# A change to a kernel

A Trainium2 kernel in raw Bass. Each change is traced through the code before it is run; then its result is given, and at the end why.

## The inputs

From the reference program:

~~~python
D_MODEL = 1024
BATCH = 1
SEQ = 256
DEPTH = 1
DEC_BATCH = 8
DEC_SEQ = 4
PAST_LEN = 2048
PAGE_SIZE = 128
POOL_WINDOWS = (2, 4, 8, 16)
POOL_GROUPS = len(POOL_WINDOWS)
POOL_GROUP_DIM = 128
POOL_DIM = POOL_GROUPS * POOL_GROUP_DIM
POOL_BUF = max(POOL_WINDOWS) - 1
N_HEADS = 8
HEAD_DK = 128
HEAD_DV = 128
QK_DIM = N_HEADS * HEAD_DK
V_DIM = N_HEADS * HEAD_DV
CONV_WIDTH = 4
CONV_DIM = 2 * QK_DIM + V_DIM
DELTA_CHUNK = 64
N_GROUPS = 4
EXPERTS_PER_GROUP = 8
N_EXPERTS = N_GROUPS * EXPERTS_PER_GROUP
TOP_K = 2
D_EXPERT = 256
IN_DIM = POOL_DIM + CONV_DIM + 2 * N_HEADS + V_DIM + 2 * D_MODEL
SPLITS = [int(s) for s in np.cumsum([POOL_DIM, CONV_DIM, N_HEADS, N_HEADS, V_DIM, D_MODEL])]
EPS = 1e-6
kernel_name = 'hybrid_pool_gdn_hmoe_step'
_drawn_inputs = setup_inputs
def setup_inputs(seed: int = 0) -> dict:
    key = jax.random.key(seed)
    ks = jax.random.split(key, 28)
    f32 = jnp.float32
    L = DEPTH
    def nrm(k, shape, scale):
        return jax.random.normal(k, shape, f32) * scale
    dt = jax.random.uniform(ks[11], (L, N_HEADS), f32, 0.001, 0.1)
    return {
        'x_prompt': nrm(ks[0], (BATCH, SEQ, D_MODEL), 1.0),
        'x_sample': nrm(ks[1], (DEC_BATCH, DEC_SEQ, D_MODEL), 1.0),
        'cache_pool': nrm(ks[2], (L, DEC_BATCH, POOL_BUF, POOL_DIM), 1.0),
        'cache_conv': nrm(ks[3], (L, DEC_BATCH, CONV_WIDTH - 1, CONV_DIM), 1.0),
        'state_delta': nrm(ks[4], (L, DEC_BATCH, N_HEADS, HEAD_DK, HEAD_DV), 0.3),
        'norm1_w': 1.0 + nrm(ks[5], (L, D_MODEL), 0.02),
        'w_in': nrm(ks[6], (L, D_MODEL, IN_DIM), D_MODEL ** -0.5),
        'w_pool': nrm(ks[7], (L, POOL_GROUPS, POOL_GROUP_DIM, POOL_GROUP_DIM), POOL_GROUP_DIM ** -0.5),
        'pool_scale': 1.0 + nrm(ks[8], (L, POOL_DIM), 0.1),
        'w_conv': nrm(ks[9], (L, CONV_WIDTH, CONV_DIM), CONV_WIDTH ** -0.5),
        'a_log': jnp.log(jax.random.uniform(ks[10], (L, N_HEADS), f32, 1.0, 16.0)),
        'dt_bias': jnp.log(jnp.expm1(dt)),
        'o_norm_w': 1.0 + nrm(ks[12], (L, HEAD_DV), 0.02),
        'w_branch_pool': nrm(ks[13], (L, POOL_DIM, D_MODEL), POOL_DIM ** -0.5),
        'w_branch_delta': nrm(ks[14], (L, V_DIM, D_MODEL), V_DIM ** -0.5),
        'w_out': nrm(ks[15], (L, D_MODEL, D_MODEL), D_MODEL ** -0.5),
        'norm2_w': 1.0 + nrm(ks[16], (L, D_MODEL), 0.02),
        'w_router_group': nrm(ks[17], (L, D_MODEL, N_GROUPS), D_MODEL ** -0.5),
        'b_router_group': nrm(ks[18], (L, N_GROUPS), 0.01),
        'w_router_expert': nrm(ks[19], (L, D_MODEL, N_GROUPS, EXPERTS_PER_GROUP), D_MODEL ** -0.5),
        'b_router_expert': nrm(ks[20], (L, N_GROUPS, EXPERTS_PER_GROUP), 0.01),
        'w_gate': nrm(ks[21], (L, N_EXPERTS, D_MODEL, D_EXPERT), D_MODEL ** -0.5),
        'w_up': nrm(ks[22], (L, N_EXPERTS, D_MODEL, D_EXPERT), D_MODEL ** -0.5),
        'w_down': nrm(ks[23], (L, N_EXPERTS, D_EXPERT, D_MODEL), D_EXPERT ** -0.5),
        'final_norm_w': 1.0 + nrm(ks[24], (D_MODEL,), 0.02),
    }
def setup_inputs(seed=0):
    import zlib
    import numpy as np
    out = dict(_drawn_inputs(seed))
    spreads = {}
    factors = {'b_router_expert': 5.374, 'final_norm_w': 2.856}
    for name, (base, spread) in spreads.items():
        noise = np.random.default_rng([zlib.crc32(name.encode()), seed]).standard_normal(out[name].shape)
        drawn = base * np.exp(spread * noise) if base else spread * noise
        out[name] = __import__('jax').numpy.asarray(drawn.astype(out[name].dtype))
    for name, factor in factors.items():
        out[name] = (out[name] * factor).astype(out[name].dtype)
    return out
~~~

## The kernel

This version passes the check below. Parts that the changes do not touch are left out, as marked.

~~~python
from contextlib import ExitStack
import concourse.bass as bass
from concourse import mybir
F32 = mybir.dt.float32
I32 = mybir.dt.int32
U32 = mybir.dt.uint32
ALU = mybir.AluOpType
ACT = mybir.ActivationFunctionType
AX = mybir.AxisListType
P = 128
D = 1024
KD = D // P
TP = 256
BD, TD = 8, 4
TS = BD * TD
T = TP + TS
TILES = [P, P, TS]
NT = len(TILES)
H = 8
DK = 128
NG = 4
PBUF = 15
CW = 4
NQKV = 3 * H
# ... lines 25 to 39 left out
EPS = 1e-6
SLOT = 8 * 256
RA = 6
# ... lines 43 to 48 left out
ARENA = 50560
CE = CW - 1 + TP
EW = CE + BD * (CW - 1 + TD)
PE0 = PBUF + TP
# ... lines 53 to 55 left out
RAWN = EW - RAWC
LEAD_GATES = 9
Z_AHEAD = 2
LATE_GATES = range(N_GATE + LEAD_GATES, N_PROJ)
# ... lines 60 to 68 stand in the diff
EVEN_GATES, ODD_GATES = (8, 9, 11, 12), (2, 3, 4, 5)
UPS, DOWNS = (13, 14, 15, 6), (7, 10, 0, 1)
N_SLOTS = 16
WO_STEPS = [(2, None)] + [(t, j) for t in range(2) for j in range(WO_ITEMS)]
LAST_STEP = len(WO_STEPS) - 1
ORDER = (2, 0, 1)
LOGIT_BANK, RANK_BANK = {2: 6, 0: 7, 1: 6}, {2: 6, 0: 7, 1: 7}
ROW_BANK = (5, 6, 7, 2)
PIECES = [(0, 0), (1, 0), (0, 1), (1, 1), (2, None)]
NY = len(PIECES)
PEEL = 2
FIRST_TURNS, TURN = 1 + NT + 2, 1 + 2 + 1 + NT
def hybrid_step(nc, x_prompt, x_sample, cache_pool, cache_conv, state_delta, norm1_w, w_in, w_pool,
# ... lines 82 to 84 left out
                new_delta_prompt, new_pool_sample, new_conv_sample, new_delta_sample):
    x_rows = [x_prompt[0, 0:P, :], x_prompt[0, P:TP, :], x_sample.rearrange("b t d -> (b t) d")]
    y_rows = [y_prompt[0, 0:P, :], y_prompt[0, P:TP, :], y_sample.rearrange("b t d -> (b t) d")]
    def dram(name, shape, dt=F32):
        return nc.dram_tensor(name, shape, dt, kind="Internal").ap()
# ... lines 90 to 96 left out
    with ExitStack() as ctx:
        def sb(name, shape, dt=F32):
# ... lines 99 to 101 left out
        ps = [ctx.enter_context(nc.psum_tensor(f"ps{i}", [P, 512], F32)) for i in range(8)]
        arena = sb("arena", [P, ARENA])
# ... lines 104 to 113 left out
        X = low.take(2 * H * P)
        XT = low.take(2 * H * P).rearrange("p (g i) -> p g i", i=P)
        aqT = low.take(2 * H * P).rearrange("p (g i) -> p g i", i=P)
# ... lines 117 to 123 left out
        St = X[:, 2 * 4 * P:2 * H * P].rearrange("p (h v) -> p h v", h=H)
# ... lines 125 to 128 left out
        qkvT = high.take(NQKV * T).rearrange("p (c t) -> p c t", c=NQKV)
        zT = high.take(H * T).rearrange("p (c t) -> p c t", c=H)
        gT = high.take(2 * KD * T).rearrange("p (c t) -> p c t", c=2 * KD)
        xt = gT.rearrange("p c t -> p (c t)")[:, 0:NT * D].rearrange("p (n d) -> p n d", n=NT)
        work0 = high.at
# ... lines 134 to 140 left out
        at = T * 9 + 4 * 32
# ... lines 142 to 150 left out
        oTok = hT.rearrange("p k t -> p (k t)")[:, 0:2 * D].rearrange("p (n d) -> p n d", n=2)
        ypT = high.take(NG * T).rearrange("p (g t) -> p g t", g=NG)
        cT = rows_d.rearrange("p r h i -> p (r h i)")[:, 0:NQKV * BD * (CW - 1)].rearrange("p (c r) -> p c r", c=NQKV)
        pcT = rbd_room[:, 0:NG * BD * PBUF].rearrange("p (c r) -> p c r", c=NG)
        RB = high.take(3 * TP).rearrange("p (r t) -> p r t", r=3)
# ... lines 156 to 159 left out
        smallT = high.take(P)
# ... lines 161 to 166 left out
        rb_room = RB.rearrange("p r t -> p (r t)")
        rb_room4 = arena[:, small_at - P - TP - 3 * TP:small_at - P]
        wpool = rb_room[:, P:P + NG * P].rearrange("p (g d) -> p g d", g=NG)
        wab = rb_room[:, P + NG * P:P + NG * P + KD * 2 * H].rearrange("p (k n) -> p k n", k=KD)
        wk = Cut(work0)
        Xd = wk.take(256)
        And = wk.take(256)
        prod = wk.take(256)
        room = wk.take(3 * H * TS)
        rbd = room[0:TS].rearrange("p (g r j i) -> p g r j i", g=SET, r=3, j=2)
        def quads(v):
            return v.rearrange("p (j e) -> p j e", j=2)
        Rq, oq, tmpq = [quads(room[:, 2 * P * i:2 * P * i + 2 * P]) for i in range(3)]
        Dq, aqq, Nq, tq, IAq, N2q, TTq = [quads(wk.take(2 * TS)) for _ in range(7)]
        kq, vnq = quads(wk.take(2 * P)), quads(wk.take(2 * P))
        vx = rb_room4.rearrange("p (b e) -> p b e", b=BD)
        zb = X.rearrange("p (g r n) -> p g r n", g=SET, r=2)
        zb_at = RA * SLOT + 2 * H * P
        assert wk.at <= work1, (wk.at, work1)
        eye4_16 = eye4[:, 0:2 * H]
        def by_tile(v, n):
            return v.rearrange("p (g c) -> p g c", c=n)
        Xc, Yt = by_tile(X[:, 0:2 * H * TILE], TILE), by_tile(X[:, 6 * H * TILE:8 * H * TILE], TILE)
# ... lines 190 to 200 stand in the diff
            n = 1
            for d in dims:
                n *= d
            v = sc[:, scat[0]:scat[0] + n]
# ... lines 205 to 209 left out
        ss1, rs1 = scal(NT), scal(NT)
        ab = scal(NT, 2 * H)
        beta, g_ = scal(NT, H), scal(NT, H)
        t1, t2, t3, t4 = scal(NT, H), scal(NT, H), scal(NT, H), scal(NT, H)
        Gc, Gl = scal(NT, H), scal(NT, H)
        rqk = scal(NT, 2 * H)
        rq, rk = rqk[:, :, 0:H], rqk[:, :, H:2 * H]
        brk, nber, kds, eGl = scal(NT, H), scal(NT, H), scal(NT, H), scal(NT, H)
        nGc = scal(NT, H)
# ... lines 219 to 222 left out
        oss, orr = scal(NT, H), scal(NT, H)
# ... lines 224 to 275 left out
        state = [v if i < 2 else (v.rearrange("p r h i -> p (r h i)") if i == 2 else v).rearrange("p (b v) -> p b v", b=BD)
# ... lines 277 to 298 left out
        S = Sems()
# ... lines 300 to 316 left out
        def _(sp):
            for n in ORDER:
                sp.dma_start(xt[0:TILES[n], n, :], x_rows[n]).then_inc(X_IN[n], 16)
            sp.dma_start(wab, w_in[0, :, AB_C:Z_C].rearrange("(k p) n -> p k n", p=P)).then_inc(S["misc_in"], 16)
            def diagonal_blocks():
                sp.wait_ge(S["prep_done"], H)
                sp.dma_start(a_image, AT.rearrange("p g i -> p (g i)")).then_inc(S["diag"], 16)
                sp.wait_ge(S["diag"], 16 * 2)
# ... lines 325 to 327 left out
                sp.wait_ge(S["sub_done"], 1)
                for m in range(8):
                    to = x_image[16 * m:16 * m + 16, :].rearrange("i (g c) -> g i c", c=TILE)
                    sp.dma_start(to[:, :, 16 * (m % 2):16 * (m % 2) + 16],
                                 Xd[16 * m:16 * m + 16, :].rearrange("g (i c) -> g i c", i=16)).then_inc(S["diag"], 16)
                sp.wait_ge(S["diag"], 16 * 18)
                sp.wait_ge(S["sd_pe"], 2)
                sp.dma_start(X[:, 0:2 * H * TILE], x_image).then_inc(S["diag"], 16)
            for i in range(A_ITEMS):
                if i >= RA:
                    s, v = item_read(i - RA)
                    sp.wait_ge(s, v)
                to = slots[i % RA]
# ... lines 341 to 351 left out
                sp.dma_start(to.rearrange("p (k n) -> p k n", n=src.shape[2]), src).then_inc(ring_in[i % RA], 16)
                if i == RA + 15:
                    sp.wait_ge(S["memsets"], 1)
                    sp.dma_start(x_image, X[:, 0:2 * H * TILE]).then_inc(S["diag"], 16)
                if i == DIAG_AT:
                    diagonal_blocks()
            def part_load(w, table, e, s):
                src = table[0, e] if isinstance(e, int) else table[0, bass.ds(e, 1)].rearrange("e a b -> (e a) b")
                a = src.shape[0] // P
                sp.dma_start(slots[s].rearrange("p (a n) -> p a n", a=a),
                             src.rearrange("(p a) n -> p a n", a=a)).then_inc(ring_in[s], 16)
            def gates(q, first, u):
                sp.wait_ge(S["m_gate"], q - 1)
                for e, s in enumerate(ODD_GATES if u else EVEN_GATES):
                    part_load(q, w_gate, first + e, s)
            def ups_downs(q, first):
                sp.wait_ge(S["m_up"], q)
                for e, s in enumerate(UPS):
                    part_load(q, w_up, first + e, s)
# ... lines 371 to 377 stand in the diff
            sp.wait_ge(S["bd_dve"], KD)
            for e, s in enumerate(UPS):
                part_load(0, w_up, e, s)
            for e, s in enumerate(DOWNS):
                if s == 7:
                    sp.wait_ge(S["out_dma"], 32)
                if s < RA:
                    held, v = item_read(max(i for i in range(A_ITEMS) if i % RA == s))
                    sp.wait_ge(held, v)
                part_load(0, w_down, e, s)
            for e, s in enumerate(ODD_GATES):
                held, v = item_read(max(i for i in range(A_ITEMS) if i % RA == s))
                sp.wait_ge(held, v)
# ... lines 391 to 398 left out
            sp.wait_ge(S["route"], 1)
            end = sp.value_load(more_i[0:1, 0:1], min_val=0, max_val=MORE_MAX) + QUADS // 2
# ... lines 401 to 403 left out
            for n in range(2):
                sp.wait_ge(S["fin_y"], 1 + n)
                sp.dma_start(y_rows[n], x2[:, n, :]).then_inc(S["yout"], 16)
            sp.wait_ge(S["fin_y"], 3)
            for j in range(4):
                sp.dma_start(y_rows[2][:, 256 * j:256 * j + 256], x2s[TS * j:TS * j + TS, :]).then_inc(S["yout"], 16)
            sp.wait_ge(S["yout"], 16 * 6)
        @block.gpsimd
        def _(pool):
            chain = [0]
            def link(ins):
                chain[0] += 1
                ins.then_inc(S["pool_chain"], 1)
                pool.wait_ge(S["pool_chain"], chain[0])
# ... lines 418 to 493 left out
            def spread(v, m, n):
                return v.unsqueeze(2).to_broadcast([m, v.shape[1], n])
            pool.wait_ge(S["conv"], NQKV)
            pool.wait_ge(S["wp_pe"], NG)
            def row_masks():
                for i, v in enumerate((g_, brk, rqk[:, :, 0:H])):
                    mask = U4[:, :] if i == 0 else ident[0:TS, 0:TS]
                    by_set = v[0:TS, 2, :].rearrange("p (j g) -> p g j", g=SET)
                    nc.gpsimd.tensor_tensor(rbd[:, :, i], mask.unsqueeze(1).unsqueeze(1).to_broadcast([TS, SET, 2, TS]),
                                            by_set.unsqueeze(3).to_broadcast([TS, SET, 2, TS]), ALU.mult).then_inc(S["decrb"], 1)
            def own_columns(j):
                for g in range(SET):
                    for i, c in enumerate((SET * j + g, H + SET * j + g)):
                        at = zb_at + (2 * g + i) * BD * TS
                        to = arena[:, at:at + BD * (TS + TD)].rearrange("p (b n) -> p b n", b=BD)[:, :, 0:TD]
# ... lines 509 to 512 left out
            for h in range(H):
# ... lines 514 to 524 left out
                if h == 2:
                    nc.gpsimd.memset(XT, 0.0).then_inc(S["memsets"], 1)
# ... lines 527 to 531 left out
            for h in range(H):
                nc.gpsimd.tensor_tensor(state[h], state[h], eGd[:, h, :].unsqueeze(2).to_broadcast([P, BD, P]),
                                        ALU.mult).then_inc(S["sd_mul"], 1)
            pool.wait_ge(S["sd_out"], 16 * H)
            fill(strU[:, :], P, [[1, P]], -1, -1, ALU.is_ge)
            link(nc.gpsimd.iota(column_no[:, :], pattern=[[1, P]], base=0, channel_multiplier=0,
                                allow_small_or_imprecise_dtypes=True))
            link(nc.gpsimd.memset(same_tok[:, :], 0.0))
            for shift in range(-P + TS, P, TS):
                link(nc.gpsimd.affine_select(out=same_tok[:, :], in_=same_tok[:, :], compare_op=ALU.not_equal, fill=1.0,
# ... lines 542 to 548 stand in the diff
                pool.wait_ge(S["wo_dve"], n + 1)
                if t == 2:
                    for g in range(4):
                        own = slice(TS * g, TS * g + TS)
                        ins = nc.gpsimd.tensor_tensor(x2d[own, :, own], x2s[own, :].rearrange("p (q k) -> p k q", k=KD),
                                                      n2bs[own, :].rearrange("p (q k) -> p k q", k=KD), ALU.mult)
# ... lines 555 to 558 left out
                else:
                    cols = slice(256 * j, 256 * j + 256)
# ... lines 561 to 563 left out
            for k in range(4):
                v = cf[:, :, k:k + 1] if k < 2 else w12[:, :, k - 2:k - 1]
                for t, m in enumerate(TILES):
# ... lines 567 to 570 left out
        def _(act):
            chain = [0]
            def link(ins):
                chain[0] += 1
                ins.then_inc(S["act_chain"], 1)
                act.wait_ge(S["act_chain"], chain[0])
# ... lines 577 to 584 left out
            def load_states(j):
                for h in range(SET * j, SET * j + SET):
                    act.dma_start(state[h], state_delta[0, :, h].rearrange("b k v -> k b v")).then_inc(S[f"s_in{j}"], 16)
            act.wait_ge(S["xn"], 1)
            nc.scalar.activation(t4[:, 0, 0:1], t4[:, 0, 0:1], ACT.Sqrt)
            def x_square(t):
                m = TILES[t]
                act.wait_ge(X_IN[t], 16)
                nc.scalar.activation(stage[0:m, D * t:D * t + D], xt[0:m, t, :], ACT.Square,
                                     accum_out=ss1[0:m, t:t + 1]).then_inc(S["sq_sum"], 1)
            def x_root(t):
                act.wait_ge(S["mean_sq"], ORDER.index(t) + 1)
                nc.scalar.activation(rs1[0:TILES[t], t:t + 1], rs1[0:TILES[t], t:t + 1], ACT.Sqrt).then_inc(S["root"], 1)
# ... lines 598 to 690 left out
            def pool_rows(g):
                act.wait_ge(S["wp_pe"], g + 1)
                nc.scalar.activation(ypT[:, g, :], ps[7][:, 0:T], ACT.Copy,
                                     scale=smallT[:, 104 + g:105 + g]).then_inc(S["wp_ev"], 1)
# ... lines 695 to 698 left out
            nc.scalar.activation(stage[0:PBUF, 0:512], ps[2][0:PBUF, :], ACT.Copy).then_inc(S["newp_ev"], 1)
            nc.scalar.activation(stage[0:TS, 512:1024], ps[6][0:TS, :], ACT.Copy).then_inc(S["newp_ev"], 1)
# ... lines 701 to 725 left out
            def inner_copies():
                act.wait_ge(S["merge"], 1)
                act.wait_ge(S["memsets"], 4)
                for i in range(2):
                    own = slice(TILE * i, TILE * i + TILE)
                    nc.scalar.activation(X64[own, :, own], Xc[own], ACT.Copy).then_inc(S["xt_ev"], 1)
            def y_middle():
                act.wait_ge(S["y_pe"], 2)
                for i in (3, 1):
                    own = slice(TILE * i, TILE * i + TILE)
                    nc.scalar.activation(flat(Yt[own]), ps[2][own, :], ACT.Copy).then_inc(S["y_ev"], 1)
            def y_outer():
                act.wait_ge(S["y_pe"], 3)
                nc.scalar.activation(flat(Y64[:, 0:H]), ps[2][HALF:P, :], ACT.Copy).then_inc(S["y_ev"], 1)
            def outer_back():
                act.wait_ge(S["xx_pe"], 3)
                nc.scalar.activation(XT[0:HALF, 0:H, HALF:P], by_tile(ps[3][0:HALF, :], HALF), ACT.Copy,
                                     scale=-1.0).then_inc(S["merge"], 1)
            for i, chained in enumerate((None, inner_copies, y_middle, None, y_outer, outer_back, None)):
                if i != 1 and chained:
                    chained()
                evac(LATE_GATES[i])
                if i == 1:
# ... lines 749 to 787 stand in the diff
                act.dma_start(x2s[TS * j:TS * j + TS, :], x_rows[2][:, 256 * j:256 * j + 256]).then_inc(S["x_in"], 16)
            def norm_rows(full_to, packed_to, w, done):
                act.dma_start(full_to, w.partition_broadcast(P)).then_inc(S[done], 16)
                for j in range(4):
# ... lines 792 to 794 left out
            def step_square(n):
# ... lines 796 to 798 left out
                nc.scalar.activation(xgT_room[:, 256 * (n % 8):256 * (n % 8) + 256], src, ACT.Square,
                                     accum_out=oss[:, t, 0 if t == 2 else j:(0 if t == 2 else j) + 1]).then_inc(S["wo_sq"], 1)
            def flip_evac(n):
                t, j = WO_STEPS[n]
                act.wait_ge(S["h2_t"], n + 1)
                if t == 2:
                    nc.scalar.activation(h2T[:, :, TP:T].rearrange("p (g c) t -> p c g t", c=2),
                                         ps[2][:, 0:256].rearrange("p (c g t) -> p c g t", c=2, g=4), ACT.Copy).then_inc(S["h2_ev"], 1)
                else:
                    nc.scalar.activation(h2T[:, 2 * j:2 * j + 2, P * t:P * t + P],
                                         ps[2 + n % 2][:, 0:256].rearrange("p (c t) -> p c t", c=2), ACT.Copy).then_inc(S["h2_ev"], 1)
            def root(t):
                act.wait_ge(S["z_dve"], 2 * ORDER.index(t) + 1)
                nc.scalar.activation(rs1[:, t:t + 1], rs1[:, t:t + 1], ACT.Sqrt).then_inc(S["z_root"], 1)
            def scale_rows(t):
# ... lines 814 to 817 left out
                nc.scalar.activation(v, v, ACT.Copy, scale=rs1[:, t:t + 1]).then_inc(S["xp"], 1)
# ... lines 819 to 841 left out
            def rows_in(q, u):
                act.wait_ge(S["m_g1"], q + 1)
                wait_from(S["m_up"], q - 1)
                nc.scalar.activation(xgT[u][:, 4:8, :].rearrange("p k t -> p (k t)"), ps[1][:, :],
                                     ACT.Copy).then_inc(S["m_xg1"], 1)
# ... lines 847 to 873 left out
            for j, (t, half) in enumerate(PIECES):
# ... lines 875 to 877 left out
                to = lead[:, t:t + 1] if half == 0 else tail_sq[:, t:t + 1]
                nc.scalar.activation(dn[:, 0:n] if t == 2 else xgT_room[:, n * j:n * j + n], src, ACT.Square,
                                     accum_out=to).then_inc(S["wo_sq"], 1)
# ... lines 881 to 886 left out
        def _(pe):
            mm = nc.tensor.matmul
            def flip(out, in_, m):
                return nc.tensor.transpose(out, in_, ident[0:m, 0:m])
# ... lines 891 to 924 left out
            def squares(j):
# ... lines 926 to 1018 left out
            QUAD = [slice(TS * g, TS * g + TS) for g in range(SET)]
# ... lines 1020 to 1078 left out
            TILES_AT = [slice(TILE * i, TILE * i + TILE) for i in range(4)]
# ... lines 1080 to 1082 left out
            def state_unit(u):
# ... lines 1084 to 1089 left out
                for i in range(2):
                    own = QUAD[2 * p + i]
# ... lines 1092 to 1112 left out
            def middle_y(k):
                if k == BESIDE:
                    pe.wait_ge(S["merge"], 1)
# ... lines 1116 to 1121 left out
            def middle_xx(k):
                if k == BESIDE:
                    pe.wait_ge(S["y_ev"], 3)
                    pe.wait_ge(S["merge"], 5)
                for g in share(k):
                    for a, b_ in ((0, 1), (2, 3)):
                        own = TILES_AT[b_]
                        mm(ps[4][TILES_AT[a], TILE * g:TILE * g + TILE], Yt[own, g, :], XT[own, g, own], start=True, stop=True)
                    own = TILES_AT[1]
                    last = mm(ps[3][own, TILE * g:TILE * g + TILE], XT[own, g, own], Yt[own, g, :], start=True, stop=True)
                if k == KD - 1:
                    last.then_inc(S["xx_pe"], 1)
            def outer_y(k):
                if k == BESIDE:
                    pe.wait_ge(S["merge"], 6)
# ... lines 1137 to 1142 left out
            def outer_xx(k):
                if k == BESIDE:
                    pe.wait_ge(S["merge"], 8)
                    pe.wait_ge(S["y_ev"], N_YEV)
                for g in share(k):
                    last = mm(ps[3 + g // H][0:HALF, HALF * (g % H):HALF * (g % H) + HALF], Y64[:, g, :], XT[HALF:P, g, HALF:P],
                              start=True, stop=True)
                if k == KD - 1:
                    last.then_inc(S["xx_pe"], 1)
            for i, chained in enumerate((inner_y, inner_xx, middle_y, middle_xx, outer_y, outer_xx, None)):
                proj(LATE_GATES[i], chained)
# ... lines 1154 to 1192 stand in the diff
                item = IN_ITEMS + d // 4
# ... lines 1194 to 1231 stand in the diff
                    ring_wait(item)
                if d >= 2:
                    pe.wait_ge(S["bd_dve"], d - 1)
                w = slots[item % RA].rearrange("p (k n) -> p k n", k=KD)
                for k in range(KD):
                    last = mm(ps[2 + d % 2][:, 0:T], w[:, k, P * (d % 2):P * (d % 2) + P], zT[:, k, :],
# ... lines 1238 to 1242 left out
            def wo_half(n, ks):
                t, j = WO_STEPS[n]
                bank = ps[4 + n % 2]
                for k in ks:
                    if t == 2:
                        for q in range(WO_ITEMS):
                            w = slots[(A_ITEMS - WO_ITEMS + q) % RA].rearrange("p (k n) -> p k n", k=KD)
                            last = mm(bank[TS * q:TS * q + TS, 0:256], merged[:, k, TP:T], w[:, k, :],
# ... lines 1251 to 1278 left out
            def step_rank(t, earlier, own):
                bank = ps[RANK_BANK[t]]
# ... lines 1281 to 1380 left out
            def quad_products(i, u, final=False):
# ... lines 1382 to 1415 left out
                for j, (t, half) in enumerate(PIECES):
                    bank = ps[4 if (NY * u + j) % 2 else 7]
# ... lines 1418 to 1441 left out
        def _(dve):
            V = nc.vector
            chain = [0]
            def link(ins):
                chain[0] += 1
                ins.then_inc(S["dve_chain"], 1)
                dve.wait_ge(S["dve_chain"], chain[0])
# ... lines 1449 to 1451 left out
            def spread(v, m, n):
                return v.unsqueeze(2).to_broadcast([m, v.shape[1], n])
# ... lines 1454 to 1457 left out
                V.tensor_scalar(rs1[0:m, t:t + 1], ss1[0:m, t:t + 1], 1.0 / D, EPS, ALU.mult, ALU.add).then_inc(S["mean_sq"], 1)
# ... lines 1459 to 1499 left out
            for n in range(NQKV):
# ... lines 1501 to 1545 left out
                if n == N_V + 3:
                    dve.wait_ge(S["ssd"], 5)
                    for t, m in enumerate(TILES):
                        by_head = ps[7][0:m, P * t:P * t + P].rearrange("p (g c) -> p c g", g=4)
# ... lines 1550 to 1556 left out
                if n == N_V + 5:
# ... lines 1558 to 1569 left out
                    for g in range(SET):
                        own = slice(TS * g, TS * g + TS)
# ... lines 1572 to 1663 left out
                    V.tensor_tensor(v, v, ps[6 + i][:, :], ALU.add).then_inc(S["sdn_dve"], 1)
# ... lines 1665 to 1696 left out
            def inner_merge():
# ... lines 1698 to 1702 left out
                V.tensor_tensor(Xc, Xc, by_tile(ps[4][:, :], TILE), ALU.subtract).then_inc(S["merge"], 1)
                dve.wait_ge(S["memsets"], 4)
                dve.wait_ge(S["merge"], 1)
                for i in (3, 1, 2, 0):
                    own = slice(TILE * i, TILE * i + TILE)
                    V.transpose(XT[own, :, own], Xc[own]).then_inc(S["merge"], 1)
            def negated(to, src):
                V.tensor_scalar(to, src, -1.0, None, ALU.mult).then_inc(S["merge"], 1)
            def middle_merge():
                dve.wait_ge(S["xx_pe"], 2)
                negated(X64[TILE:HALF, :, 0:TILE], by_tile(ps[3][TILE:HALF, :], TILE))
                for i in (2, 0):
                    own = slice(TILE * i, TILE * i + TILE)
                    negated(XT[own, :, TILE * i + TILE:TILE * i + 2 * TILE], by_tile(ps[4][own, :], TILE))
            def outer_merge():
# ... lines 1718 to 1721 left out
                negated(XT[0:HALF, H:2 * H, HALF:P], by_tile(ps[4][0:HALF, :], HALF))
# ... lines 1723 to 1725 left out
            state_adds(2)
            middle_merge()
            state_adds(3)
            spread_v(1)
# ... lines 1730 to 1783 stand in the diff
                V.tensor_tensor(merged[:, d, :], gT[:, d, :], gT[:, KD + d, :], ALU.add).then_inc(S["bd_dve"], 1)
            dve.wait_ge(S["cols"], 1)
            V.tensor_tensor(wr[:, :, :], wr[:, :, :], spread(smallT[:, 109:117], P, RW), ALU.mult).then_inc(S["bd_dve"], 1)
            dve.wait_ge(S["x_in"], 16 * (1 + 6))
# ... lines 1788 to 1792 left out
            def row_scale(t):
                if t == 2:
                    dve.wait_ge(S["ssq_pe"], 1)
                    V.tensor_scalar(rs1[:, 2:3], ps[7][:, 0:1], 1.0 / D, EPS, ALU.mult, ALU.add).then_inc(S["z_dve"], 1)
                else:
                    dve.wait_ge(S["wo_sq"], 4 * t + 5)
                    V.tensor_scalar(rs1[:, t:t + 1], oss[:, t, WO_ITEMS - 1:WO_ITEMS], lead[:, t:t + 1], 1.0 / D, ALU.add,
                                    ALU.mult).then_inc(S["z_dve"], 1)
                dve.wait_ge(S["z_root"], ORDER.index(t) + 1)
                V.reciprocal(rs1[:, t:t + 1], rs1[:, t:t + 1]).then_inc(S["z_dve"], 1)
# ... lines 1803 to 1896 left out
            def quad_acts(i, u, final=False):
# ... lines 1898 to 1914 left out
                for j, (t, half) in enumerate(PIECES):
                    bank = ps[4 if (NY * u + j) % 2 else 7]
# ... lines 1917 to 1974 left out
    for i, shape in enumerate(_OUTS):
# ... lines 1976 to 1979 left out
~~~

## The check

Each version is built for the chip and then run in the instruction-level simulator with its race detector on. The run must end, and the outputs must be finite and agree with the reference within bounds. A version can fail by a data race, a semaphore race, a deadlock, NaN or inf, wrong values, a read of memory that it has not written, or a refusal by the build. The simulator fills memory that was never written with NaN and refuses most reads of bytes that still belong to an earlier tile.

## Change 1, to the kernel above

~~~diff
--- before.py
+++ after.py
@@ -60,9 +60,9 @@
 TILE, HALF = 32, P // 2
 BESIDE = 2
 N_MERGE, N_YEV = 10, 5
-BP_AT = {2 * d + 2: d for d in range(KD)}
-OSQ = [n + 3 for n in range(2 * H)]
-SQUARES = 2 * H + 2
+GROUPS = [(c, hg) for c in range(2) for hg in range(2)]
+N_Y = len(GROUPS) + 1
+BP_BANK = [1 if d < 4 else d % 2 for d in range(KD)]
 SET = 4
 UNITS = [(j, p, half) for j in range(2) for p in range(2) for half in range(2)]
 DIAG_AT = (N_GATE + 2) // 2 + RA - 1
@@ -190,11 +190,8 @@
         half = by_tile(X[:, 2 * H * TILE:6 * H * TILE], HALF)
         X64, Y64 = half[0:HALF], half[HALF:P]
         XTc = by_tile(arena[:, work0 + 256:work0 + 256 + 2 * H * TILE], TILE)
-        rbf = RB.rearrange("p r t -> p (r t)")
-        R = [rbf[:, 0:P], rbf[:, P:2 * P]]
-        vn = [rbf[:, 2 * P:3 * P], rbf[:, 3 * P:4 * P]]
-        kd = [rbf[:, 4 * P:5 * P], rbf[:, 5 * P:6 * P]]
-        osq = [prod[:, 0:P], prod[:, P:2 * P]]
+        R4, vn4 = rb_room4[:, 0:4 * P], rb_room4[:, 4 * P:8 * P]
+        kd4 = arena[:, work0 + 256:work0 + 256 + 4 * P]
         sc = sb("sc", [P, 768])
         scat = [0]
         def scal(*dims):
@@ -371,7 +368,7 @@
                 sp.wait_ge(S["m_dn1"], q)
                 for e, s in enumerate(DOWNS):
                     part_load(q, w_down, first + e, s)
-            sp.wait_ge(S["y_done"], 6)
+            sp.wait_ge(S["y_done"], N_Y)
             sp.wait_ge(S["sd_out"], 16 * H)
             for e, s in enumerate(EVEN_GATES):
                 part_load(0, w_gate, e, s)
@@ -542,7 +539,7 @@
                                              base=shift, pattern=[[-1, P]], channel_multiplier=1))
             link(nc.gpsimd.memset(wr[:, :, NGR:8], 0.0))
             nc.gpsimd.memset(rb_[:, NGR:8], LOW).then_inc(S["cols"], 1)
-            pool.wait_ge(S["y_done"], 6)
+            pool.wait_ge(S["y_done"], N_Y)
             link(nc.gpsimd.memset(x2d, 0.0))
             pool.wait_ge(S["nb_in"], 16 * 5)
             for n, (t, j) in enumerate(WO_STEPS):
@@ -749,39 +746,36 @@
                     chained()
             def scan_vn(n):
                 act.wait_ge(S["vn_pe"], n + 1)
-                if n >= 2:
-                    act.wait_ge(S["s_pe"], n - 1)
-                nc.scalar.activation(vn[n % 2], ps[4][:, 0:P], ACT.Copy).then_inc(S["vn_ev"], 1)
-            squares = [0]
-            def o_square(src, t, h):
-                n = squares[0]
-                squares[0] += 1
-                if n >= 2:
-                    act.wait_ge(S["osq"], n - 1)
-                nc.scalar.activation(osq[n % 2], src, ACT.Square, scale=1.0 if t == 2 else rqk[:, t, h:h + 1],
-                                     accum_out=oss[:, t, h:h + 1]).then_inc(S["osq"], 1)
-            def scan_o(n):
-                c, h = divmod(n, H)
-                act.wait_ge(S["o_pe"], n + 1)
-                src = ps[5][:, 0:P]
-                nc.scalar.activation(oTok[:, c, h * P:(h + 1) * P], src, ACT.Copy, scale=rqk[:, c, h:h + 1])
-                o_square(src, c, h)
+                nc.scalar.activation(vn4, ps[3][:, :], ACT.Copy).then_inc(S["vn_ev"], 1)
+            def o_squares(n):
+                c, hg = GROUPS[n]
+                for i in range(SET):
+                    h = SET * hg + i
+                    act.wait_ge(S["o_pe"], SET * n + i + 1)
+                    nc.scalar.activation(oTok[:, c, h * P:(h + 1) * P], ps[4][:, P * i:P * i + P], ACT.Square,
+                                         scale=rqk[:, c, h:h + 1], accum_out=oss[:, c, h:h + 1]).then_inc(S["osq"], 1)
+            def o_root(n, v):
+                act.wait_ge(S["o_mean"], n + 1)
+                nc.scalar.activation(v, v, ACT.Sqrt).then_inc(S["o_root"], 1)
+            def store_states(heads):
+                for h in heads:
+                    act.wait_ge(S["sdn_dve"], 4 * (h // 2) + 4)
+                    act.dma_start(new_delta_sample[0, :, h].rearrange("b k v -> k b v"), state[h]).then_inc(S["sd_out"], 16)
+            nc.scalar.activation(t4[:, 0, 0:1], t4[:, 0, 0:1], ACT.Sqrt)
             act.wait_ge(S["decdve"], 9)
             for j in range(2):
-                o_square(oq[:, j], 2, j)
-            for n in range(2 * H + 1):
-                if n < 2 * H:
-                    scan_vn(n)
-                if n >= 1:
-                    scan_o(n - 1)
-                if n < H:
-                    act.wait_ge(S["sdn_dve"], 4 * (n // 2) + 4)
-                    act.dma_start(new_delta_sample[0, :, n].rearrange("b k v -> k b v"), state[n]).then_inc(S["sd_out"], 16)
-            act.wait_ge(S["s_ev"], 2 * H)
+                nc.scalar.activation(tmpq[:, j], oq[:, j], ACT.Square, accum_out=oss[:, 2, j:j + 1]).then_inc(S["osq"], 1)
+            for n, (c, hg) in enumerate(GROUPS):
+                scan_vn(n)
+                if n == 0:
+                    o_root(0, orr[:, 2, 0:2])
+                o_squares(n)
+                o_root(n + 1, orr[:, c, SET * hg:SET * hg + SET])
+                if n < 2:
+                    store_states(range(SET * n, SET * n + SET))
+            act.wait_ge(S["s_ev"], len(GROUPS))
             act.dma_start(new_delta_prompt[0, 0].rearrange("h k v -> k h v"), St).then_inc(S["out_dma"], 16)
-            act.wait_ge(S["mean_sq"], NT + 1)
-            nc.scalar.activation(orr, orr, ACT.Sqrt).then_inc(S["root"], 1)
-            act.wait_ge(S["y_done"], 6)
+            act.wait_ge(S["y_done"], N_Y)
             for n in range(2):
                 act.dma_start(x2[:, n, :], x_rows[n]).then_inc(S["x_in"], 16)
             for j in range(4):
@@ -1154,39 +1148,61 @@
                 state_unit(i)
             state_unit(len(UNITS) - 1)
             def scan_a(n):
-                c, h = divmod(n, H)
-                if n >= 2:
-                    pe.wait_ge(S["kd_done"], n - 1)
-                if n == 1:
-                    pe.wait_ge(S["merge"], N_MERGE)
-                bank = ps[2 + n % 2]
-                flip(bank[:, 0:P], qkvT[:, 2 * H + h, P * c:P * c + P], P)
-                last = flip(bank[:, P:2 * P], qkvT[:, H + h, P * c:P * c + P], P)
+                c, hg = GROUPS[n]
+                heads = list(enumerate(range(SET * hg, SET * hg + SET)))
+                pe.wait_ge(S["R_done"], n)
+                for i, h in heads:
+                    last = flip(ps[2][:, P * i:P * i + P], qkvT[:, 2 * H + h, P * c:P * c + P], P)
+                last.then_inc(S["v_pe"], 1)
+                pe.wait_ge(S["kd_done"], n)
+                for i, h in heads:
+                    last = flip(ps[5][:, P * i:P * i + P], qkvT[:, H + h, P * c:P * c + P], P)
+                last.then_inc(S["k_pe"], 1)
                 if c == 1:
-                    pe.wait_ge(S["s_ev"], h + 1)
-                    last = mm(bank[:, 2 * P:3 * P], qkvT[:, H + h, P:TP], St[:, h, :], start=True, stop=True)
-                last.then_inc(S["vt_pe"], 1)
+                    pe.wait_ge(S["s_ev"], hg + 1)
+                    for i, h in heads:
+                        last = mm(ps[0][:, P * i:P * i + P], qkvT[:, H + h, P:TP], St[:, h, :], start=True, stop=True)
+                    last.then_inc(S["ks_pe"], 1)
             def scan_b(n):
-                c, h = divmod(n, H)
+                c, hg = GROUPS[n]
                 pe.wait_ge(S["R_done"], n + 1)
+                pe.wait_ge(S["vn_ev"], n)
                 if n == 0:
                     pe.wait_ge(S["merge"], N_MERGE)
-                if n >= 1:
-                    pe.wait_ge(S["vn_ev"], n)
-                mm(ps[4][:, 0:P], XT[:, 2 * h + c, :], R[n % 2], start=True, stop=True).then_inc(S["vn_pe"], 1)
+                for i in range(SET):
+                    last = mm(ps[3][:, P * i:P * i + P], XT[:, 2 * (SET * hg + i) + c, :], R4[:, P * i:P * i + P], start=True, stop=True)
+                last.then_inc(S["vn_pe"], 1)
             def scan_c(n):
-                c, h = divmod(n, H)
+                c, hg = GROUPS[n]
                 pe.wait_ge(S["vn_ev"], n + 1)
+                pe.wait_ge(S["on"], n + 1 if n else 0)
+                for i in range(SET):
+                    h = SET * hg + i
+                    o = ps[4][:, P * i:P * i + P]
+                    if c == 1:
+                        mm(o, qkvT[:, h, P:TP], St[:, h, :], start=True, stop=False)
+                    mm(o, aqT[:, 2 * h + c, :], vn4[:, P * i:P * i + P], start=(c == 0), stop=True).then_inc(S["o_pe"], 1)
                 pe.wait_ge(S["kd_done"], n + 1)
-                if n >= 1:
-                    pe.wait_ge(S["osq"], OSQ[n - 1])
-                if n >= 1:
+                if n == 0:
+                    pe.wait_ge(S["sdn_dve"], 2 * len(UNITS))
+                else:
                     pe.wait_ge(S["s_ev"], n)
-                o = ps[5][:, 0:P]
-                if c == 1:
-                    mm(o, qkvT[:, h, P:TP], St[:, h, :], start=True, stop=False)
-                mm(o, aqT[:, 2 * h + c, :], vn[n % 2], start=(c == 0), stop=True).then_inc(S["o_pe"], 1)
-                mm(ps[0][:, 0:P], kd[n % 2], vn[n % 2], start=True, stop=True).then_inc(S["s_pe"], 1)
+                for i in range(SET):
+                    last = mm(ps[6][:, P * i:P * i + P], kd4[:, P * i:P * i + P], vn4[:, P * i:P * i + P], start=True, stop=True)
+                last.then_inc(S["s_pe"], 1)
+            def sample_out():
+                pe.wait_ge(S["on"], 1)
+                for j in range(2):
+                    last = flip(ps[7][:, P * j:P * j + P], oq[:, j], P)
+                last.then_inc(S["ot_pe"], 1)
+            def scan_out(n):
+                c, hg = GROUPS[n]
+                pe.wait_ge(S["on"], n + 2)
+                pe.wait_ge(S["y_done"], n + 1)
+                for i in range(SET):
+                    h = SET * hg + i
+                    last = flip(ps[7][:, P * i:P * i + P], oTok[:, c, h * P:(h + 1) * P], P)
+                last.then_inc(S["ot_pe"], 1)
             def ring_wait(item):
                 pe.wait_ge(ring_in[item % RA], 16 * (item // RA + 1))
             def branch_pool(d):
@@ -1194,38 +1210,39 @@
                 if d % 4 == 0:
                     ring_wait(item)
                 if d >= 1:
-                    pe.wait_ge(S["bp_dve"], d)
+                    pe.wait_ge(S["bp_dve"], d if d < 4 else d - 1)
                 w = slots[item % RA].rearrange("p (k n) -> p k n", k=NG)
                 for k in range(NG):
-                    last = mm(ps[1][:, 0:T], w[:, k, P * (d % 4):P * (d % 4) + P], ypT[:, k, :],
+                    last = mm(ps[BP_BANK[d]][:, 0:T], w[:, k, P * (d % 4):P * (d % 4) + P], ypT[:, k, :],
                               start=(k == 0), stop=(k == NG - 1))
                 last.then_inc(S["bp_pe"], 1)
             pe.wait_ge(S["proj_free"], free[N_PROJ - 1])
-            for n in range(2 * H + 2):
-                if n < 2 * H:
-                    scan_a(n)
-                if 1 <= n < 2 * H + 1:
-                    scan_b(n - 1)
-                if n >= 2:
-                    scan_c(n - 2)
-                if n in BP_AT:
-                    branch_pool(BP_AT[n])
-            pe.wait_ge(S["s_ev"], 2 * H)
-            pe.wait_ge(S["bp_dve"], KD)
-            pe.wait_ge(S["sdn_dve"], 2 * len(UNITS))
-            for j in range(2):
-                for t, m in enumerate(TILES):
-                    pe.wait_ge(S["on"], t + 1)
-                    if j == 0 and t == 0:
-                        pe.wait_ge(S["osq"], SQUARES)
-                    bank = ps[2 + NT * j + t]
-                    if t == 2:
-                        last = flip(bank[:, 0:P], oq[:, j], P)
-                    for q in range(4 if t < 2 else 0):
-                        h = 4 * j + q
-                        last = flip(bank[:, q * m:(q + 1) * m], oTok[0:m, t, h * P:(h + 1) * P], m)
-                    last.then_inc(S["ot_pe"], 1)
-            pe.wait_ge(S["y_done"], 6)
+            scan_a(0)
+            scan_b(0)
+            branch_pool(0)
+            scan_c(0)
+            scan_a(1)
+            scan_b(1)
+            branch_pool(1)
+            scan_c(1)
+            scan_a(2)
+            branch_pool(2)
+            scan_b(2)
+            sample_out()
+            scan_c(2)
+            scan_a(3)
+            branch_pool(3)
+            scan_b(3)
+            scan_out(0)
+            scan_c(3)
+            scan_out(1)
+            branch_pool(4)
+            scan_out(2)
+            branch_pool(5)
+            branch_pool(6)
+            scan_out(3)
+            branch_pool(7)
+            pe.wait_ge(S["y_done"], N_Y)
             for d in range(KD):
                 item = IN_ITEMS + BP_ITEMS + d // 2
                 if d % 2 == 0:
@@ -1730,54 +1747,107 @@
             outer_merge()
             for u in range(5, len(UNITS)):
                 state_adds(u)
+            def by_head(v):
+                return v.rearrange("p (h e) -> p h e", h=SET)
             def scan_r(n):
-                c, h = divmod(n, H)
-                dve.wait_ge(S["vt_pe"], n + 1)
-                bank = ps[2 + n % 2]
-                if n >= 2:
-                    dve.wait_ge(S["vn_pe"], n - 1)
-                    dve.wait_ge(S["s_pe"], n - 1)
-                ins = V.tensor_scalar(R[n % 2], bank[:, 0:P], beta[:, c, h:h + 1], None, ALU.mult)
+                c, hg = GROUPS[n]
+                own = slice(SET * hg, SET * hg + SET)
+                dve.wait_ge(S["v_pe"], n + 1)
+                dve.wait_ge(S["vn_pe"], n)
+                ins = V.tensor_tensor(by_head(R4), by_head(ps[2][:, :]), spread(beta[:, c, own], P, P), ALU.mult)
                 if c == 1:
                     link(ins)
-                    ins = V.scalar_tensor_tensor(R[n % 2], bank[:, 2 * P:3 * P], nber[:, c, h:h + 1], R[n % 2],
-                                                 ALU.mult, ALU.add)
+                    dve.wait_ge(S["ks_pe"], hg + 1)
+                    for i in range(SET):
+                        at = slice(P * i, P * i + P)
+                        ins = V.scalar_tensor_tensor(R4[:, at], ps[0][:, at], nber[:, c, SET * hg + i:SET * hg + i + 1], R4[:, at],
+                                                     ALU.mult, ALU.add)
                 ins.then_inc(S["R_done"], 1)
-                V.tensor_scalar(kd[n % 2], bank[:, P:2 * P], kds[:, c, h:h + 1], None, ALU.mult).then_inc(S["kd_done"], 1)
+            def scan_kd(n):
+                c, hg = GROUPS[n]
+                own = slice(SET * hg, SET * hg + SET)
+                dve.wait_ge(S["k_pe"], n + 1)
+                dve.wait_ge(S["s_pe"], n)
+                V.tensor_tensor(by_head(kd4), by_head(ps[5][:, :]), spread(kds[:, c, own], P, P), ALU.mult).then_inc(S["kd_done"], 1)
             def scan_s(n):
-                c, h = divmod(n, H)
+                c, hg = GROUPS[n]
                 dve.wait_ge(S["s_pe"], n + 1)
                 if c == 0:
-                    ins = V.tensor_copy(St[:, h, :], ps[0][:, 0:P])
+                    ins = V.tensor_copy(St[:, SET * hg:SET * hg + SET, :], by_head(ps[6][:, :]))
                 else:
-                    ins = V.scalar_tensor_tensor(St[:, h, :], St[:, h, :], eGl[:, 1, h:h + 1], ps[0][:, 0:P],
-                                                 ALU.mult, ALU.add)
+                    for i in range(SET):
+                        h = SET * hg + i
+                        ins = V.scalar_tensor_tensor(St[:, h, :], St[:, h, :], eGl[:, 1, h:h + 1], ps[6][:, P * i:P * i + P],
+                                                     ALU.mult, ALU.add)
                 ins.then_inc(S["s_ev"], 1)
+            def o_mean(n, squares, to, src):
+                dve.wait_ge(S["osq"], squares)
+                V.tensor_scalar(to, src, 1.0 / P, EPS, ALU.mult, ALU.add).then_inc(S["o_mean"], 1)
+            def scan_mean(n):
+                c, hg = GROUPS[n]
+                own = slice(SET * hg, SET * hg + SET)
+                o_mean(n + 1, 2 + SET * (n + 1), orr[:, c, own], oss[:, c, own])
+            def scan_norm(n):
+                c, hg = GROUPS[n]
+                own = slice(SET * hg, SET * hg + SET)
+                dve.wait_ge(S["o_root"], n + 2)
+                link(V.reciprocal(orr[:, c, own], orr[:, c, own]))
+                link(V.tensor_tensor(orr[:, c, own], orr[:, c, own], rqk[:, c, own], ALU.mult))
+                v = by_head(oTok[:, c, 4 * P * hg:4 * P * hg + 4 * P])
+                V.tensor_tensor(v, by_head(ps[4][:, :]), spread(orr[:, c, own], P, P), ALU.mult).then_inc(S["on"], 1)
+            def sample_norm():
+                dve.wait_ge(S["o_root"], 1)
+                link(V.reciprocal(orr[:, 2, 0:2], orr[:, 2, 0:2]))
+                V.tensor_tensor(oq, oq, spread(orr[:, 2, 0:2], P, P), ALU.mult).then_inc(S["on"], 1)
+            def gated(n):
+                dve.wait_ge(S["ot_pe"], n + 1)
+                if n == 0:
+                    v, src = zT[:, :, TP:T], ps[7][:, 0:2 * P].rearrange("p (h t) -> p h t", h=H)
+                else:
+                    c, hg = GROUPS[n - 1]
+                    v, src = zT[:, SET * hg:SET * hg + SET, P * c:P * c + P], by_head(ps[7][:, :])
+                V.scalar_tensor_tensor(v, src, smallT[:, 108:109], v, ALU.mult, ALU.mult).then_inc(S["y_done"], 1)
             def branch_pool(d):
                 dve.wait_ge(S["bp_pe"], d + 1)
-                V.scalar_tensor_tensor(gT[:, d, :], gT[:, d, :], 1.0, ps[1][:, 0:T], ALU.add, ALU.mult).then_inc(S["bp_dve"], 1)
+                V.scalar_tensor_tensor(gT[:, d, :], gT[:, d, :], 1.0, ps[BP_BANK[d]][:, 0:T], ALU.add, ALU.mult).then_inc(S["bp_dve"], 1)
             dve.wait_ge(S["merge"], N_MERGE)
             dve.wait_ge(S["proj_free"], free[N_PROJ - 1])
-            for n in range(2 * H + 2):
-                if n < 2 * H:
-                    scan_r(n)
-                if n >= 2:
-                    scan_s(n - 2)
-                if n in BP_AT:
-                    branch_pool(BP_AT[n])
-            dve.wait_ge(S["osq"], SQUARES)
-            V.tensor_scalar(orr, oss, 1.0 / P, EPS, ALU.mult, ALU.add).then_inc(S["mean_sq"], 1)
-            dve.wait_ge(S["root"], NT + 1)
-            link(V.reciprocal(orr, orr))
-            for t, m in enumerate(TILES):
-                v = oTok[:, t].rearrange("p (h e) -> p h e", h=H) if t < 2 else oq
-                V.tensor_tensor(v, v, spread(orr[:, t, 0:v.shape[1]], P, P), ALU.mult).then_inc(S["on"], 1)
-            for j in range(2):
-                for t, m in enumerate(TILES):
-                    dve.wait_ge(S["ot_pe"], NT * j + t + 1)
-                    v = zT[:, 4 * j:4 * j + 4, P * t:P * t + m]
-                    V.scalar_tensor_tensor(v, ps[2 + NT * j + t][:, 0:4 * m].rearrange("p (h t) -> p h t", h=4),
-                                           smallT[:, 108:109], v, ALU.mult, ALU.mult).then_inc(S["y_done"], 1)
+            dve.wait_ge(S["sdn_pe"], len(UNITS))
+            scan_r(0)
+            scan_kd(0)
+            o_mean(0, 2, orr[:, 2, 0:2], oss[:, 2, 0:2])
+            branch_pool(0)
+            scan_s(0)
+            scan_r(1)
+            scan_kd(1)
+            sample_norm()
+            scan_mean(0)
+            scan_norm(0)
+            branch_pool(1)
+            scan_s(1)
+            scan_r(2)
+            scan_kd(2)
+            branch_pool(2)
+            scan_mean(1)
+            scan_norm(1)
+            gated(0)
+            scan_s(2)
+            scan_r(3)
+            scan_kd(3)
+            branch_pool(3)
+            scan_mean(2)
+            scan_norm(2)
+            gated(1)
+            scan_s(3)
+            gated(2)
+            scan_mean(3)
+            scan_norm(3)
+            branch_pool(4)
+            gated(3)
+            branch_pool(5)
+            branch_pool(6)
+            gated(4)
+            branch_pool(7)
             for d in range(KD):
                 dve.wait_ge(S["bd_pe"], d + 1)
                 link(V.scalar_tensor_tensor(gT[:, KD + d, :], gT[:, KD + d, :], 1.0, ps[2 + d % 2][:, 0:T], ALU.add, ALU.mult))
~~~

### Trace

1. The hunks, in order.
   - Constants: `GROUPS` = (0,0),(0,1),(1,0),(1,1); `N_Y` = 5; `BP_BANK` = 1,1,1,1,0,1,0,1.
   - Buffers: `R4` and `vn4` are 512 columns each of `rb_room4`; `kd4` is 512 columns at `work0 + 256`.
   - SP and Pool: the `y_done` target goes from 6 to `N_Y`.
   - ACT: four-head `scan_vn` from ps[3], `o_squares` from ps[4], `o_root`, `store_states`.
   - PE: scan_a on ps[2], ps[5], ps[0]; scan_b on ps[3]; scan_c on ps[4], ps[6]; transposes on ps[7]; branch_pool on ps[1]/ps[0].
   - DVE: matching evacuations, means, norms and gates. New semaphores: `v_pe`, `k_pe`, `ks_pe`, `o_mean`, `o_root`.

2. Is `rb_room4` free at `scan_r(0)`? It is aliased by `vx`, an operand region of the sample state work. DVE runs `dve.wait_ge(S["sdn_pe"], len(UNITS))` before the first R4 write. The exact `sdn_pe` increments are left out; at one per unit, 8 covers all units. R4 + vn4 fill exactly 8*128 = 1024 columns, the size of `vx`. `kd4` lies on `And`/`prod`, also `XTc` (2*8*32 = 512). Its write follows `merge >= 10`, after the PE's outer products. Closed by that wait as far as the lines show.

3. First PSUM uses. ps[2] at scan_a(0): its last reader was `y_outer`, and `outer_xx` waited `y_ev >= N_YEV`. ps[3] at scan_b(0): `merge >= 10` covers both copies out of it. ps[4] at scan_c(0) comes after that same wait. ps[6] waits `sdn_dve >= 16`, two adds per unit over 8 units; that also frees ps[7] for sample_out. ps[5] and ps[0] follow `proj_free`; the projection bank choice is left out.

4. Reuse of scan operands. scan_r(n) waits `vn_pe >= n` before rewriting R4; scan_kd(n) waits `s_pe >= n` before rewriting kd4. ACT rewrites vn4 after `vn_pe >= n + 1`; PE issued scan_c(n-1) before scan_b(n), and the Trainium skill's TensorE page says matmuls complete in program order. For n=2, ps[0] is written after `s_ev >= 1` and read after `ks_pe >= 1`; for n=3, `R_done >= 3` frees it. scan_s(2) rewrites St only after `s_pe >= 3`, past its readers. These close.

5. Branch pool banks. d=4 writes ps[0] with `bp_dve >= 3`; scan_r(3) had finished with ps[0], by PE's earlier `R_done >= 4`. d=5 reuses ps[1] after `bp_dve >= 4`; d=6 needs 5 and d=7 needs 6, so each bank's previous read is finished.

6. Can the queues cycle? Trip 0: DVE produces R and kd, ACT produces vn, PE reaches scan_c(0). Trip 1: PE scan_c(1) wants `on >= 2`; DVE supplies sample_norm and scan_norm(0) before scan_s(1). Middle: DVE gated(0) wants `ot_pe >= 1`; PE sample_out precedes scan_c(2), whose `on >= 3` came from scan_norm(1), placed before gated(0). Last: scan_c(3) wants `on >= 4` and `s_ev >= 3`, both earlier on DVE than scan_s(3). gated(3) uses scan_out(2), needing `on >= 4` and `y_done >= 3`; gated(4) uses scan_out(3), needing `on >= 5` and `y_done >= 4`. No cycle appears. `y_done` ends at 5.

7. ACT counts. Sample squares give `osq` = 2, then 6, 10, 14, 18, equal to `2 + SET * (n + 1)`. `o_root(n + 1)` waits `o_mean >= n + 2`; scan_norm waits `o_root >= n + 2`. store_states needs `sdn_dve` 8 at head 3 and 16 at head 7. All are supplied. The ACT square's main output into oTok is overwritten by scan_norm only after all four squares.

8. Shapes. Sample transposes give 2*128 columns, viewed as 8 heads of 32, matching `zT[:, :, TP:T]`. The prompt view is 4 heads of 128. Vector operations take at most one PSUM input each. No illegal operand is seen.

9. Is ps[4] ordered between PE and ACT inside one group? PE runs `mm(o, aqT[...], vn4[...], start=(c == 0), stop=True).then_inc(S["o_pe"], 1)` for each i, with `o = ps[4][:, P * i:P * i + P]`. For n=0, i=0 it writes columns 0 to 127 and raises `o_pe` to 1. It then issues i=1 into columns 128 to 255 with no wait between.
   ACT runs `act.wait_ge(S["o_pe"], SET * n + i + 1)`. For n=0, i=0 that is 1, so it reads `ps[4][:, 0:128]` while PE may be writing columns 128 to 255 of the same 2 KiB bank, over all 128 partitions. At i=1 the wait is 2, beside PE's write of i=2. In group 2 the wait is 9, beside two matmuls into columns 128 to 255.

10. Could another wait separate them? PE's next wait is `kd_done`, after all four heads; nothing on PE waits for `osq` inside the loop. ACT has already passed `o_root(0)` before the squares, and that does not require more of `o_pe`. The ranges are disjoint in bytes, but the Trainium skill's PSUM page says TensorE writing and ScalarE reading one bank × quadrant at once is a collision, disjoint columns included, and that ordering must be by bank. The question stays open: nothing orders these accesses. Four separate start=True products in one bank are numerically sound, since each pair closes before the next start.

11. Later readers of ps[4]: `scan_norm` waits all four squares, and scan_c(n+1) waits `on >= n + 2`. ps[2], ps[3], ps[5], ps[6], ps[7] and ps[0] signal only on the last matmul of a group, so they lack this overlap.

12. `y_done` = 5 now precedes branch_pool(7), which still reads `ypT`. SP gate loads, ACT x loads and Pool's x2d memset may start at that count. The placements of `x2d`, `x2` and the high slots are left out, so no overlap is claimed.

13. Ranking: the printed fault is the ps[4] bank shared by PE's writes for head i+1 and ACT's squares of head i, met in group 0. Its window opens on the first `o_pe` increment, as the PE's next matmul is ready. The counts give no deadlock and the data flow gives right values otherwise. The forecast is a PSUM bank conflict, with some chance that disjoint columns are not reported.

Verdict before the run: it fails with a data race (chance of passing: 36 in 100).

### Result

The version failed with a data race.

~~~text
PsumBankConflict: PSUM bank conflict (core 0): Activation READ(ps4) and the earlier PE WRITE(ps4) both use PSUM bank 4, partitions 0-31, and nothing orders them: the earlier instruction is PE instruction #1041 and engine Activation is only synchronized with PE instructions through #1038.
Prior Instruction I-2789 :  PE Matmult out=[dt.float32@ps4_set+384:[[512, 128], [1, 128]]] in=[dt.float32@arena_set+48815:[[50560, 128], [1, 128]], dt.float32@arena_set+19200:[[50560, 128], [1, 128]]] start_tensor_calc=True stop_tensor_calc=True tile_size=(128, 128) tile_position=(0, 0)  update:S[o_pe]++1
Current Instruction I-1214 : ACT Activation wait:S[o_pe]>=1 out=[dt.float32@arena_set+24576:[[50560, 128], [1, 128]], dt.float32@sc_set+548:[[768, 128], [1, 1]]] in=[dt.float32@ps4_set:[[512, 128], [1, 128]], 0, dt.float32@sc_set+246:[[768, 128], [1, 1]], 0] func=ActivationFunctionType.Square  update:S[osq]++1
~~~

## Trying a fix

Step 9 found it: PE #1041 writes `ps4` from column 384 (`i` = 3), while ACT waits `o_pe` >= 1, synchronized only through #1038 (`i` = 0). A repair must make each group's first square wait for all four heads; ACT's wait alone suffices.

~~~diff
--- before.py
+++ after.py
@@ -752,5 +752,5 @@
                 for i in range(SET):
                     h = SET * hg + i
-                    act.wait_ge(S["o_pe"], SET * n + i + 1)
+                    act.wait_ge(S["o_pe"], SET * (n + 1))
                     nc.scalar.activation(oTok[:, c, h * P:(h + 1) * P], ps[4][:, P * i:P * i + P], ACT.Square,
                                          scale=rqk[:, c, h:h + 1], accum_out=oss[:, c, h:h + 1]).then_inc(S["osq"], 1)
~~~

The targets become 4, 8, 12 and 16, so every square follows the last `o` product of its group; the next group still waits for `on`. PE has no wait between the four increments, so no cycle arises. `osq` totals stay 2, 6, 10, 14, 18. The remaining risk is a hidden second fault: early `y_done` against buffers whose placement is left out, or reuse of `tmpq` and `ps[5]`. Passing is likelier than not. Chance of passing: 75 in 100.

The patched version passed the check.

The run confirms that the group-sized wait clears the reported conflict and that no further fault shows in the simulator; the patched version was not run on a chip. The patch cures the fault. It gives up the overlap of a group's early squares with its later output products, and the change's four-head layout stays. The wait now repeats one target four times per group, so a single wait before the loop would do. The "must" before the patch is too strong: PE could instead wait for `osq` before each later head, which would also order the pair.

## Why change 1 failed

The deciding rule, given by the message and by the Trainium skill's PSUM page, is that ordering goes by bank and quadrant; disjoint bytes do not excuse it.

Before the change, ps[5] held one head's output at a time. ACT waited for that head's `o_pe`, and PE's next write there waited for `S["osq"]` at `OSQ[n - 1]`, so writer and reader alternated.

A chip would be harmed if the accesses overlap: that page measured a TensorE write against a ScalarE read on one bank × quadrant as a `PSUM_COLLISION`, status 1004, with mostly wrong data for the reader, at disjoint columns too.

The trace in hindsight. The trace's forecast of failure was right. Step 9 decided it, and step 10 showed that no other wait orders the pair. Step 9 named the second head's write; the message names the fourth, part of the same unordered run.

The result settles step 13's doubt: disjoint columns are reported. Step 2 (`sdn_pe` increments), step 3 (the projection's bank choice) and step 12 (placement of `x2d` and `x2`) rested on left-out lines. The patched version's pass clears them in the simulator only.

To carry over. When per-head PSUM results share a bank and quadrant, check that a reader on another engine is ordered against every matmul there, even one into other columns: either the reader waits for the last matmul of the group, or each later matmul waits for the read.
